# A change to a kernel

A Trainium2 kernel in raw Bass for eight cores. Each change is traced through the code before it is run; then its result is given, and at the end why.

## The inputs

From the reference program:

~~~python
D_MODEL = 1024
BATCH = 8
SEQ = 2048
DEPTH = 1
D_MIX = D_MODEL
FOX_HEADS = 8
FOX_HEAD_DIM = 64
FOX_WIDTH = FOX_HEADS * FOX_HEAD_DIM
MLSTM_HEADS = 4
MLSTM_HEAD_DIM = 128
MLSTM_WIDTH = MLSTM_HEADS * MLSTM_HEAD_DIM
MLSTM_CONV = 4
MLSTM_CHUNK = 64
Q_BLOCK = 128
IN_COLS = 3 * FOX_WIDTH + FOX_HEADS + 3 * MLSTM_WIDTH + 2 * MLSTM_HEADS + MLSTM_WIDTH
D_FF = 2816
FFN_CONV = 3
N_MOD = 6
EPS = 1e-6
def setup_inputs(seed: int = 0) -> dict:
    key = jax.random.key(seed)
    ks = jax.random.split(key, 24)
    f32 = jnp.float32
    nrm = lambda k, shape: jax.random.normal(k, shape, f32)
    x = nrm(ks[0], (BATCH, SEQ, D_MODEL))
    c = nrm(ks[1], (BATCH, D_MODEL))
    w_ada = nrm(ks[2], (DEPTH, D_MODEL, N_MOD * D_MODEL)) * (0.5 * D_MODEL ** -0.5)
    b_ada = 0.02 * nrm(ks[3], (DEPTH, N_MOD * D_MODEL))
    g_pre_mix = 1.0 + 0.05 * nrm(ks[4], (DEPTH, D_MODEL))
    g_post_mix = 1.0 + 0.05 * nrm(ks[5], (DEPTH, D_MODEL))
    w_in = nrm(ks[6], (DEPTH, D_MODEL, IN_COLS)) * D_MODEL ** -0.5
    b_gate = jnp.concatenate([
        3.0 + 0.5 * nrm(ks[7], (DEPTH, FOX_HEADS)),
        0.1 * nrm(ks[8], (DEPTH, MLSTM_HEADS)),
        3.0 + 0.5 * nrm(ks[9], (DEPTH, MLSTM_HEADS))],
        axis=-1)
    mlstm_conv_w = nrm(ks[10], (DEPTH, MLSTM_CONV, 2 * MLSTM_WIDTH)) * MLSTM_CONV ** -0.5
    mlstm_conv_b = 0.02 * nrm(ks[11], (DEPTH, 2 * MLSTM_WIDTH))
    g_mlstm_head = 1.0 + 0.05 * nrm(ks[12], (DEPTH, MLSTM_WIDTH))
    w_out = nrm(ks[13], (DEPTH, D_MIX, D_MODEL)) * D_MIX ** -0.5
    g_pre_ffn = 1.0 + 0.05 * nrm(ks[14], (DEPTH, D_MODEL))
    g_post_ffn = 1.0 + 0.05 * nrm(ks[15], (DEPTH, D_MODEL))
    w_up = nrm(ks[16], (DEPTH, D_MODEL, 2 * D_FF)) * D_MODEL ** -0.5
    ffn_conv_w = nrm(ks[17], (DEPTH, FFN_CONV, 2 * D_FF)) * FFN_CONV ** -0.5
    ffn_conv_b = 0.02 * nrm(ks[18], (DEPTH, 2 * D_FF))
    w_down = nrm(ks[19], (DEPTH, D_FF, D_MODEL)) * D_FF ** -0.5
    return {"x": x, "c": c, "w_ada": w_ada, "b_ada": b_ada, "g_pre_mix": g_pre_mix,
            "g_post_mix": g_post_mix, "w_in": w_in, "b_gate": b_gate, "mlstm_conv_w": mlstm_conv_w,
            "mlstm_conv_b": mlstm_conv_b, "g_mlstm_head": g_mlstm_head, "w_out": w_out,
            "g_pre_ffn": g_pre_ffn, "g_post_ffn": g_post_ffn, "w_up": w_up, "ffn_conv_w": ffn_conv_w,
            "ffn_conv_b": ffn_conv_b, "w_down": w_down}
~~~

## The kernel

This version passes the check below. Parts that the changes do not touch are left out, as marked.

~~~python
import math
from contextlib import ExitStack
import numpy as np
import concourse.bass as bass
import concourse.mybir as mybir
from concourse.bass_utils import run_bass_kernel_spmd
F32 = mybir.dt.float32
BF16 = mybir.dt.bfloat16
AF = mybir.ActivationFunctionType
ALU = mybir.AluOpType
NCORES = 8
SEQ = 2048
# ... lines 13 to 16 left out
NVA = 16 * 768
# ... lines 18 to 24 left out
C_MCW = 88
C_MCB = 120
C_GMH = 128
C_FCW = 132
# ... lines 29 to 31 left out
def build_nc(debug_taps=False):
# ... lines 33 to 48 left out
    pe, act, dve, pool, sp = nc.tensor, nc.scalar, nc.vector, nc.gpsimd, nc.sync
    def xblk(d, blk):
        return d.rearrange("(c p) t -> p c t", p=128)[:, :, blk * 512:(blk + 1) * 512]
    with ExitStack() as st:
        def sem(name):
            return st.enter_context(nc.semaphore(name))
        def sbt(stack, name, F, dt):
            return stack.enter_context(nc.sbuf_tensor("sb_" + name, [128, F], dt))
        def AP(t, F, off, dims, p0=0, npart=128):
            return bass.AP(t, p0 * F + off, [[F, npart]] + [list(d) for d in dims])
        PSALL = st.enter_context(nc.psum_tensor("ps", [128, 4096], F32))
        PS = [PSALL[:, i * 512:(i + 1) * 512] for i in range(8)]
# ... lines 61 to 63 left out
        onesD = sbt(st, "onesD", 128, BF16)
# ... lines 65 to 68 left out
        BIGA = sbt(st, "BIGA", 8 * 2048, BF16)
        AR = sbt(st, "AR", 8 * 2048, BF16)
        kcol = sbt(st, "kcol", 4, F32)
        BCE = sbt(st, "BCE", 1024, F32)
# ... lines 73 to 75 left out
        ident_b = cb[:, 0:128]
# ... lines 77 to 91 left out
        def end_stage():
            stages[0] += 1
            for e in (pe, act, dve, pool, sp):
                e.drain().then_inc(s_stage, 1)
                e.wait_ge(s_stage, 5 * stages[0])
        def hblk(c, blk):
            return BIGA[:, c * 2048 + blk * 512: c * 2048 + (blk + 1) * 512]
        MODJ = list(range(8, 16)) + list(range(8)) + list(range(16, 48))
        def pool_mod(s):
# ... lines 101 to 103 left out
            pool.dma_start(out=WA[s % 4][:], in_=d_wada[j * 128:(j + 1) * 128, :]).then_inc(s_wa[s % 4], 16)
        def pe_mod(s, bank):
            if s < 16:
                pe.wait_ge(s_wb[s // 2], 32)
                wt = WB[s]
            else:
                pe.wait_ge(s_wa[s % 4], 16 * (s // 4 - 3))
                wt = WA[s % 4][:]
# ... lines 112 to 114 left out
            for kc in range(8):
                i = pe.matmul(PS[bank][:, col:col + 1], wt[:, kc * 128:(kc + 1) * 128], cs_bf[:, kc:kc + 1],
                              start=(kc == 0), stop=(kc == 7))
            i.then_inc(s_modps, 1)
        def dve_mod(s, bank):
            j = MODJ[s]
            dve.wait_ge(s_modps, s + 1)
            dve.tensor_tensor(modT[:, j:j + 1], PS[bank][:, 0:1],
                              smalls[:, C_BADA + j:C_BADA + j + 1], ALU.add).then_inc(s_mod, 1)
        with ExitStack() as phB:
# ... lines 125 to 128 left out
            OTF = OT[:].bitcast(F32)
            XB = [OTF[:, i * 4096:(i + 1) * 4096] for i in range(2)]
# ... lines 131 to 136 left out
            def pool_wm(n):
                if n >= 4:
                    pool.wait_ge(s_mps, n - 3)
                ch = 8 + n % 8
                pool.dma_start(out=WM[n % 4], in_=d_wfm[ch * 128:(ch + 1) * 128, :]).then_inc(s_wm[n % 4], 16)
            with ExitStack() as ph:
                WA = [sbt(ph, f"wa{i}", 1024, BF16) for i in range(4)]
                GT = sbt(ph, "GT", 256, F32)
                GX = sbt(ph, "GX", 256, F32)
# ... lines 146 to 156 stand in the diff
                s_ln = sem("act_lnA")
                s_rstd = sem("act_rstdA")
                s_xn = sem("dve_xnA")
                s_h = sem("dve_hA")
# ... lines 161 to 170 stand in the diff
                s_k = sem("dve_k")
                s_vps = sem("pe_v")
                s_va = sem("act_va")
                s_gps = sem("pe_gates")
                s_g = sem("dve_gate_steps")
# ... lines 176 to 178 left out
                s_exp = sem("act_p")
# ... lines 180 to 195 left out
                    return PSALL[:, (g % 2) * 1024:(g % 2) * 1024 + 1024]
                def width(g):
                    return sum(t[2] for t in groups[g][2])
                def v_ones(h, j):
                    o = j * 768 + (h // 2) * 192 + (h % 2) * 64
# ... lines 201 to 207 stand in the diff
                PTA = sbt(ph, "ptf", 3 * 1024, BF16)
                RD = [BCE[:, i * 512:(i + 1) * 512] for i in range(2)]
# ... lines 210 to 227 stand in the diff
                    pool.memset(kcol[:, 2:3], 1.0).then_inc(s_const, 1)
                    for s in range(16):
                        pool.dma_start(out=WB[s], in_=d_wada[MODJ[s] * 128:(MODJ[s] + 1) * 128, :]).then_inc(s_wb[s // 2], 16)
                    pool.memset(onesD[:], 2.0 ** -10).then_inc(s_const, 1)
                    pool.memset(onesH[:], 2.0 ** -7).then_inc(s_const, 1)
                    for n, ch in enumerate((4, 0, 5, 1, 6, 2, 7, 3)):
                        pool.dma_start(out=W[ch], in_=d_wfm[ch * 128:(ch + 1) * 128, :]).then_inc(s_w[ch], 16)
# ... lines 235 to 242 stand in the diff
                    pool.wait_ge(s_qps, 16)
                    pool.wait_ge(s_kps, 16)
                    pool.wait_ge(s_vps, 16)
                    pool.wait_ge(s_gps, 4)
                    for n in range(4):
# ... lines 248 to 251 left out
                def sp_f():
                    sp.dma_start(out=smalls[:], in_=d_smalls).then_inc(s_small, 16)
                    for blk in range(4):
                        if blk == 1:
                            sp.wait_ge(s_w[0], 16)
                        if blk >= 2:
                            sp.wait_ge(s_h, 8 * (blk - 1))
# ... lines 259 to 273 stand in the diff
                                     allow_slow_non_contiguous=True).then_inc(s_bcw, 16)
# ... lines 275 to 281 stand in the diff
                    if n >= 4:
                        blk, s = (n - 4) // 12, (n - 4) % 12
                        if s >= 8:
                            pe.wait_ge(s_va, 4 * blk + s - 7)
                        elif s % 2 == 0:
                            pe.wait_ge(s_k, 2 * (4 * blk + s // 2 + 1))
                        else:
                            pe.wait_ge(s_qz, 2 * (4 * blk + s // 2 + 1))
                    return PS[n % 4]
                def pe_proj(blk, s):
                    bank = pe_bank(12 * blk + s)
                    if s < 8:
                        ch = s // 2 + (4 if s % 2 == 0 else 0)
                        if blk == 0:
                            pe.wait_ge(s_w[ch], 16)
                        for kc in range(8):
                            if s == 0:
                                pe.wait_ge(s_h, 8 * blk + kc + 1)
                            i = pe.matmul(bank, W[ch][:, kc * 128:(kc + 1) * 128], hblk(kc, blk),
                                          start=(kc == 0), stop=(kc == 7))
                        i.then_inc(s_kps if s % 2 == 0 else s_qps, 1)
                    else:
                        tt = blk * 4 + s - 8
                        if tt == 0:
                            pe.wait_ge(s_wtv, 16)
                        for kc in range(8):
                            i = pe.matmul(bank, BIGA[:, kc * 2048 + tt * 128: kc * 2048 + (tt + 1) * 128],
                                          WTV[:, kc * 528: kc * 528 + 512], start=(kc == 0), stop=(kc == 7))
                        i.then_inc(s_vps, 1)
                def pe_gates(blk):
                    if blk == 0:
                        pe.wait_ge(s_mod, 16)
                    for tt in range(blk * 4, blk * 4 + 4):
                        for kc in range(8):
                            i = pe.matmul(PS[6][:, tt * 16:(tt + 1) * 16],
                                          BIGA[:, kc * 2048 + tt * 128: kc * 2048 + (tt + 1) * 128],
                                          WTV[:, kc * 528 + 512: kc * 528 + 528], start=(kc == 0), stop=(kc == 7))
                    i.then_inc(s_gps, 1)
                def pe_f():
# ... lines 321 to 326 left out
                    for blk in range(4):
                        if blk == 3:
                            pe.wait_ge(s_h, 8 * (blk + 1))
                            pe_gates(3)
                        for s in range(12):
                            pe_proj(blk, s)
                            if blk < 3 and s == (7 if blk == 0 else 2):
                                pe_ssum(blk + 1)
                            if blk == 3 and s == 2:
                                pe.wait_ge(s_cf, 16)
                                pe.wait_ge(s_ga, 2)
# ... lines 338 to 351 stand in the diff
                        if g + 2 < len(groups):
                            pe_scores(g + 2)
                        pe_pv(g)
                        if mod_due(g):
                            pe_mod(16 + g // 3, 7)
                def pe_rows():
                    pe.wait_ge(s_cb, 16)
# ... lines 359 to 365 stand in the diff
                    h, b, tiles = groups[g]
# ... lines 367 to 372 stand in the diff
                                      QZ[:, h * 2048 + q_first + q0: h * 2048 + q_first + q0 + nq],
                                      start=True, stop=(not diag), skip_group_check=True)
                        if diag and j >= 4 * blocks[b][1]:
                            i = pe.matmul(scores(g)[:, off:off + 128], ident_b, trineg_b, start=False, stop=True,
                                          skip_group_check=True)
# ... lines 378 to 385 left out
                        i = pe.matmul(PS[4 + b % 3][:, q0:q0 + nq], v_ones(h, j), PT[g % 3][:, off:off + nq],
                                      start=(j == 0), stop=last, skip_group_check=True)
                        if last:
                            i.then_inc(s_o, 1)
                def act_square(blk):
# ... lines 391 to 397 stand in the diff
                        act.wait_ge(s_xn, 8 * blk)
                    act.activation(RSTD[:, 0:512], PS[4 + blk % 2], AF.Ln, bias=kcol[:, 0:1]).then_inc(s_ln, 1)
                    act.wait_ge(s_ln, blk + 1)
                    act.activation(RSTD[:, 0:512], RSTD[:, 0:512], AF.Exp, scale=-0.5).then_inc(s_rstd, 1)
                def act_q(blk, ch):
                    bank = PS[(12 * blk + 2 * ch + 1) % 4]
                    act.wait_ge(s_qps, 4 * blk + ch + 1)
                    for hh in range(2):
                        hq = 2 * ch + hh
                        act.activation(QZ[hh * 64:(hh + 1) * 64, hq * 2048 + blk * 512: hq * 2048 + (blk + 1) * 512],
                                       bank[hh * 64:(hh + 1) * 64, :], AF.Identity, scale=0.125).then_inc(s_qz, 1)
                def act_f():
# ... lines 410 to 414 left out
                    act.wait_ge(s_zero, 8)
                    for blk in range(4):
                        if blk in (1, 2):
                            act_square(blk + 1)
                        if blk == 3:
                            act.wait_ge(s_g, 2)
                            act.activation(SPc[:, 0:256], GX[:, 0:256], AF.Exp, scale=-1.0).then_inc(s_ga, 1)
                            act.wait_ge(s_ga, 1)
                            act.activation(SPc[:, 0:256], SPc[:, 0:256], AF.Ln, bias=kcol[:, 2:3]).then_inc(s_ga, 1)
                        act_q(blk, 0)
                        if blk in (1, 2):
                            act_rstd(blk + 1)
# ... lines 427 to 442 stand in the diff
                        act.wait_ge(s_s, g + 1)
                        act.activation(PT[g % 3][:, 0:width(g)], scores(g)[:, 0:width(g)], AF.Exp).then_inc(s_exp, 1)
                def dve_xn(blk, c):
                    dve.wait_ge(s_rstd, blk + 1)
                    xs = XB[blk % 2][:, c * 512:(c + 1) * 512]
                    dve.tensor_tensor(xs, xs, RSTD[:, 0:512], ALU.mult).then_inc(s_xn, 1)
                def dve_h(blk, c):
                    dve.wait_ge(s_xn, blk * 8 + c + 1)
                    dve.tensor_scalar(hblk(c, blk), XB[blk % 2][:, c * 512:(c + 1) * 512], der[:, c:c + 1], modT[:, c:c + 1],
                                      ALU.mult, ALU.add).then_inc(s_h, 1)
# ... lines 453 to 457 left out
                def dve_kcopy(blk, ch):
                    dve.wait_ge(s_kps, 4 * blk + ch + 1)
                    for hh in range(2):
                        hk = 2 * ch + hh
                        dve.tensor_copy(KZ[hh * 64:(hh + 1) * 64, hk * 2048 + blk * 512: hk * 2048 + (blk + 1) * 512],
                                        PS[(12 * blk + 2 * ch) % 4][hh * 64:(hh + 1) * 64, :]).then_inc(s_k, 1)
                def dve_gates1():
# ... lines 465 to 467 left out
                    dve.tensor_tensor(AP(GX, 256, 0, [[16, 16], [1, 16]]), AP(GT, 256, 0, [[16, 16], [1, 16]]),
                                      AP(smalls, NSM, C_BG, [[0, 16], [1, 16]]), ALU.add).then_inc(s_g, 1)
                    dve.memset(OFFS[:, 0:16], 0.0).then_inc(s_g, 1)
                def dve_gates2():
                    dve.wait_ge(s_gcum, 1)
                    for j in range(16):
                        dve.wait_ge(s_g, 3 + j)
                        dve.tensor_tensor(OFFS[:, (j + 1) * 16:(j + 2) * 16], PS[7][:, j * 16:(j + 1) * 16],
                                          OFFS[:, j * 16:(j + 1) * 16], ALU.add).then_inc(s_g, 1)
                    dve.wait_ge(s_g, 19)
# ... lines 478 to 484 stand in the diff
                    dve.tensor_tensor(r1, cs_f, hi, ALU.subtract).then_inc(s_g, 1)
                    dve.wait_ge(s_g, 22)
                    dve.tensor_copy(mid, r1).then_inc(s_g, 1)
                    dve.wait_ge(s_g, 23)
                    dve.tensor_tensor(lo, r1, mid, ALU.subtract).then_inc(s_g, 1)
                def dve_gates4():
                    dve.tensor_tensor(AP(AI, 64, 0, [[4, 16], [1, 4]]), AP(CS, 256, 12, [[16, 16], [1, 4]]),
                                      AP(GX, 256, 8, [[16, 16], [1, 4]]), ALU.add).then_inc(s_g, 1)
                def dve_der2():
                    dve.wait_ge(s_modps, 48)
                    dve.tensor_tensor(modT[:, 16:48], PS[7][:, 0:32], smalls[:, C_BADA + 16:C_BADA + 48],
                                      ALU.add).then_inc(s_der2, 1)
                    dve.wait_ge(s_der2, 1)
                    dve.tensor_tensor(der[:, 8:16], modT[:, 16:24], smalls[:, C_GOM:C_GOM + 8], ALU.mult).then_inc(s_der2, 1)
                    dve.scalar_tensor_tensor(der[:, 16:24], modT[:, 32:40], 1.0, smalls[:, C_GPF:C_GPF + 8],
                                             ALU.add, ALU.mult).then_inc(s_der2, 1)
                    dve.tensor_tensor(der[:, 24:32], modT[:, 40:48], smalls[:, C_GOF:C_GOF + 8], ALU.mult).then_inc(s_der2, 1)
                def dve_f():
# ... lines 503 to 509 stand in the diff
                            dve.wait_ge(s_mod, 8)
                            dve.scalar_tensor_tensor(der[:, 0:8], modT[:, 8:16], 1.0, smalls[:, C_GPM:C_GPM + 8],
                                                     ALU.add, ALU.mult).then_inc(s_der, 1)
                        if s >= 11 and s < 15:
# ... lines 514 to 538 left out
                        else:
                            dve_gates2()
                            dve_kcopy(blk, 2)
                            dve_kcopy(blk, 3)
                            dve_gates4()
                    for b, (h, qb) in enumerate(blocks):
                        c, p0, ob = h // 2, (h % 2) * 64, PS[4 + b % 3]
                        dve.wait_ge(s_o, b + 1)
                        dve.reciprocal(RD[b % 2][p0:p0 + 64, :], ob[64 - p0:128 - p0, :]).then_inc(s_rd, 1)
                        dve.wait_ge(s_rd, b + 1)
                        dve.tensor_tensor(OT[p0:p0 + 64, c * 2048 + qb * 512: c * 2048 + (qb + 1) * 512],
                                          ob[p0:p0 + 64, :], RD[b % 2][p0:p0 + 64, :], ALU.mult).then_inc(s_on, 1)
                        if b == 21:
                            dve_der2()
                pool_f()
                sp_f()
# ... lines 555 to 562 left out
            BC = [sbt(phB, f"BC{v}", 1024, F32) for v in range(3)] + [BCE]
            s_bc = sem("dma_bc_in")
            with ExitStack() as ph:
# ... lines 566 to 628 left out
                def bc4(t, F, c, inner):
                    return AP(t, F, c, [[1, 4], [0, inner]])
# ... lines 631 to 641 left out
                def pool_m():
# ... lines 643 to 647 left out
                    for i in range(3):
                        pool.memset(AP(V[i], 516, 128, [[129, 4], [1, 1]]), 1.0).then_inc(s_cinit, 1)
                    for half in range(2):
                        for i in range(8):
# ... lines 652 to 658 left out
                            pool.tensor_scalar(sg, sg, 0.5, 0.5, ALU.mult, ALU.add).then_inc(s_sg, 1)
# ... lines 660 to 695 left out
                def pool_wk(c):
                    if c >= 2:
                        pool.wait_ge(s_p, c - 1)
                    pool.tensor_tensor(h4(WK[c % 2][:]), AP(cf, 512, 128, [[0, 4], [1, 128]]), bc4(GE, 256, WG + c * 4, 128),
                                       ALU.mult).then_inc(s_wk, 1)
                def sp_m():
                    sp.dma_start(out=GMB[:], in_=bass.AP(d_gmh, 0, [[0, 128], [1, 512]])).then_inc(s_gmb, 16)
                    sp.wait_ge(s_bcw, 64)
                    sp.wait_ge(s_mps, 4)
                    for v in range(4):
                        sp.dma_start(out=BC[v][:], in_=bass.AP(d_bc, v * 1024, [[0, 128], [1, 1024]])).then_inc(s_bc, 16)
                def pe_qk(n):
# ... lines 708 to 717 left out
                    for b2 in range(2):
                        for kc in range(8):
                            i = pe.matmul(PS[2 * p + b2], WM[n % 4][:, kc * 128:(kc + 1) * 128], hblk(kc, 2 * half + b2),
                                          start=(kc == 0), stop=(kc == 7))
                    i.then_inc(s_mps, 1)
                def pe_o(t):
# ... lines 724 to 729 left out
                    for kc in range(8):
                        i = pe.matmul(PS[4 + t % 2], BIGA[:, kc * 2048 + t * 128: kc * 2048 + (t + 1) * 128],
                                      WTM[:, kc * 1024 + 512: (kc + 1) * 1024], start=(kc == 0), stop=(kc == 7))
                    i.then_inc(s_mops, 1)
                def pe_v(t):
                    if t:
                        pe.wait_ge(s_mv, t)
                    for kc in range(8):
                        i = pe.matmul(PS[0], BIGA[:, kc * 2048 + t * 128: kc * 2048 + (t + 1) * 128],
                                      WTM[:, kc * 1024: kc * 1024 + 512], start=(kc == 0), stop=(kc == 7))
                    i.then_inc(s_mvp, 1)
                def pe_yt(c):
# ... lines 742 to 744 left out
                    for h in range(4):
                        i = pe.matmul(PS[3].bitcast(BF16)[:, h * 128:(h + 1) * 128], Y[c % 2][:, h * 128:(h + 1) * 128], ident_b,
# ... lines 747 to 821 left out
                def pe_kt(c):
                    if c:
                        pe.wait_ge(s_kt, c)
                    for h in range(4):
                        i = pe.matmul(PS[2].bitcast(BF16)[:, h * 128:(h + 1) * 128],
                                      QKm[:, (4 + h) * 2048 + c * 128: (4 + h) * 2048 + (c + 1) * 128], ident_b,
                                      is_transpose=True)
                    i.then_inc(s_ktp, 1)
                def act_conv(n):
                    p, ch = n % 2, n % 8
# ... lines 832 to 834 left out
                    if n < 8:
                        act.activation(TAILS[:, ch * 3:(ch + 1) * 3], PSALL[:, 1024 * p + 1021: 1024 * p + 1024], AF.Copy)
                    act.activation(ACM[n % 3], PSALL[:, 1024 * p: 1024 * (p + 1)], AF.Identity,
                                   bias=smalls[:, C_MCB + ch: C_MCB + ch + 1],
                                   scale=smalls[:, C_MCW + ch * 4 + 3: C_MCW + ch * 4 + 4]).then_inc(s_macc, 1)
                def act_silu(n):
                    half, ch = n // 8, n % 8
                    act.wait_ge(s_mtap, tapcum(n + 1))
                    act.activation(QKm[:, ch * 2048 + half * 1024: ch * 2048 + (half + 1) * 1024], ACM[n % 3],
                                   AF.Silu).then_inc(s_qk, 1)
                def act_tanh(t):
# ... lines 846 to 848 left out
                    act.activation(SIG[t % 2], PS[4 + t % 2], AF.Tanh, scale=0.5).then_inc(s_sig, 1)
                def act_v(c):
# ... lines 851 to 853 left out
                    act.activation(AP(V[c % 3], 516, 0, [[129, 4], [1, 128]]), h4(PS[0]), AF.Copy).then_inc(s_mv, 1)
                def act_cb(c):
                    act.wait_ge(s_ct, c + 1)
                    act.activation(CB[c % 2][:], CT[:], AF.Copy).then_inc(s_cb2, 1)
                def act_sq(c):
# ... lines 859 to 861 left out
                    act.activation(SQ4[c % 2][:], PS[4 + c % 2], AF.Square, scale=128.0 ** -0.5).then_inc(s_sqm, 1)
                def act_r(c):
# ... lines 864 to 866 left out
                    act.activation(RR[:, c * 4:(c + 1) * 4], RR[:, c * 4:(c + 1) * 4], AF.Exp, scale=-0.5).then_inc(s_rr, 1)
                def act_ot(c):
                    act.wait_ge(s_ytp, c + 1)
                    act.activation(AP(OT, 16384, 4 * 2048 + c * 128, [[2048, 4], [1, 128]]),
                                   h4(PS[3].bitcast(BF16)[:, 0:512]), AF.Copy).then_inc(s_ot, 1)
                def act_m():
                    for half in range(2):
# ... lines 874 to 885 left out
                        if half == 0:
# ... lines 887 to 889 left out
                            act.activation(GE[:, 128:192], GARG[:, 128:192], AF.Exp, bias=kcol[:, 3:4], scale=2.0).then_inc(s_gca, 1)
# ... lines 891 to 909 left out
                def act_kt(c):
# ... lines 911 to 913 left out
                    act.activation(KT[c % 2][:], PS[2].bitcast(BF16)[:, 0:512], AF.Copy).then_inc(s_kt, 1)
                def dve_taps(n):
                    half, p, ch = n // 8, n % 2, n % 8
                    dve.wait_ge(s_macc, n + 1)
                    acc, base = ACM[n % 3], 1024 * p
                    for k in range(1, 4):
                        wcol = smalls[:, C_MCW + ch * 4 + 3 - k: C_MCW + ch * 4 + 4 - k]
                        if k > 1:
                            dve.wait_ge(s_mtap, tapcum(n) + (k - 1) * (2 if half else 1))
                        dve.scalar_tensor_tensor(acc[:, k:1024], PSALL[:, base: base + 1024 - k], wcol, acc[:, k:1024],
                                                 ALU.mult, ALU.add).then_inc(s_mtap, 1)
                        if half:
                            dve.scalar_tensor_tensor(acc[:, 0:k], TAILS[:, ch * 3 + 3 - k: ch * 3 + 3], wcol, acc[:, 0:k],
                                                     ALU.mult, ALU.add).then_inc(s_mtap, 1)
# ... lines 928 to 941 left out
                def dve_g_c():
# ... lines 943 to 947 left out
                    dve.tensor_tensor(GARG[:, 128:192].rearrange("p (c h) -> p c h", h=4),
                                      AP(CS, 256, 12, [[16, 16], [1, 4]]), AP(MB, 68, 4, [[4, 16], [1, 4]]),
# ... lines 950 to 958 left out
                def dve_norm_m(c):
# ... lines 960 to 965 left out
                    dve.tensor_reduce(SSQ[:, c4], h4(SQ4[c % 2][:]), mybir.AxisListType.X, ALU.add).then_inc(s_ssq, 1)
                    dve.wait_ge(s_ssq, c + 1)
                    dve.wait_ge(s_e2, 2 * (c + 1))
                    dve.tensor_tensor(RR[:, c4], SSQ[:, c4], E2[:, c4], ALU.add).then_inc(s_tt, 1)
                def dve_state(c):
# ... lines 971 to 974 left out
                    dve.tensor_tensor(h22(CT[:]), h22(CD[:]), AP(PSALL, 4096, 6 * 512, [[512, 2], [129, 2], [1, 129]]),
                                      ALU.add).then_inc(s_ct, 1)
# ... lines 977 to 1028 left out
            def pool_wu(w):
                ch = up_chunk(w)
                if w >= 4:
                    pool.wait_ge(s_ups, 4 * (w - 3))
                pool.dma_start(out=W[w % 4], in_=d_wup[ch * 128:(ch + 1) * 128, :]).then_inc(s_wu[w % 4], 16)
            with ExitStack() as ph:
                XT = [sbt(ph, f"xtC{i}", 1024, F32) for i in range(4)]
                X1 = [sbt(ph, f"x1C{i}", 1024, F32) for i in range(3)]
                H0 = [sbt(ph, f"h0C{i}", 1024, F32) for i in range(2)]
                HB = [sbt(ph, f"hbC{i}", 1024, BF16) for i in range(3)]
# ... lines 1039 to 1045 left out
                s_rs1 = sem("act_rstd1")
                s_xm = sem("dve_mix")
                s_x1 = sem("dve_x1")
                s_sq2 = sem("act_sq2")
                s_ln2 = sem("act_ln2")
# ... lines 1051 to 1057 stand in the diff
                    return d[t * 128:(t + 1) * 128, :]
                def pool_c():
# ... lines 1060 to 1066 stand in the diff
                        pool.tensor_tensor(HB[t % 3][:], H0[t % 2][:], BC[2][:], ALU.add).then_inc(s_hbp, 1)
                def sp_c():
                    for t in range(16):
                        if t >= 4:
                            sp.wait_ge(s_x1, t - 3)
                        sp.dma_start(out=XT[t % 4][:], in_=tile_rows(d_x, t)).then_inc(s_xt[t % 4], 16)
                        if t >= 4:
                            sp.dma_start(out=tile_rows(d_x1, t - 4), in_=X1[(t - 4) % 3][:]).then_inc(s_xs[(t - 4) % 3], 16)
                    for t in range(12, 16):
                        sp.wait_ge(s_x1, t + 1)
                        sp.dma_start(out=tile_rows(d_x1, t), in_=X1[t % 3][:]).then_inc(s_xs[t % 3], 16)
                    sp.wait_ge(s_xs[0], 16 * 6)
# ... lines 1079 to 1088 stand in the diff
                        ii = pe.matmul(PS[6 + t % 2].bitcast(BF16)[:, c * 128:(c + 1) * 128], HB[t % 3][:, c * 128:(c + 1) * 128],
                                       ident_b, is_transpose=True)
                    ii.then_inc(s_tp, 1)
                def pe_c():
                    for t in range(16 + 3):
                        if t < 16:
                            if t >= 3:
                                pe.wait_ge(s_xm, t - 2)
                            for kc in range(8):
                                if t == 0:
                                    pe.wait_ge(s_wo[kc], 16)
                                for hf in range(2):
                                    ii = pe.matmul(PS[2 * (t % 3) + hf], OT[:, kc * 2048 + t * 128: kc * 2048 + (t + 1) * 128],
                                                   WO[:, kc * 1024 + hf * 512: kc * 1024 + (hf + 1) * 512],
                                                   start=(kc == 0), stop=(kc == 7))
# ... lines 1104 to 1106 left out
                def act_c():
                    for t in range(16 + 3):
                        if t < 16:
                            act.wait_ge(s_ops, t + 1)
                            act.activation(JK[:], PSALL[:, 1024 * (t % 3): 1024 * (t % 3 + 1)], AF.Square, scale=1.0 / 32,
# ... lines 1112 to 1115 left out
                            act.activation(SS[:, 32 + t: 33 + t], SS[:, 32 + t: 33 + t], AF.Exp, scale=-0.5).then_inc(s_rs1, 1)
                        if 1 <= t < 17:
                            act.wait_ge(s_x1, t)
                            act.activation(JK[:], X1[(t - 1) % 3][:], AF.Square, scale=1.0 / 32,
# ... lines 1120 to 1123 left out
                            act.activation(SS[:, 47 + t: 48 + t], SS[:, 47 + t: 48 + t], AF.Exp, scale=-0.5).then_inc(s_rs2, 1)
                        if t >= 3:
                            act.wait_ge(s_tp, t - 2)
                            act.activation(AP(BIGA, 16384, (t - 3) * 128, [[2048, 8], [1, 128]]),
                                           PS[6 + (t - 3) % 2].bitcast(BF16), AF.Copy).then_inc(s_ht, 1)
                def dve_c():
                    for t in range(16 + 1):
                        if t < 16:
# ... lines 1132 to 1136 left out
                            dve.scalar_tensor_tensor(X1[t % 3][:], PSALL[:, 1024 * (t % 3): 1024 * (t % 3 + 1)],
                                                     SS[:, 32 + t: 33 + t], BC[0][:], ALU.mult, ALU.mult).then_inc(s_xm, 1)
                            dve.wait_ge(s_xm, t + 1)
                            dve.wait_ge(s_xt[t % 4], 16 * (t // 4 + 1))
                            dve.tensor_tensor(X1[t % 3][:], X1[t % 3][:], XT[t % 4][:], ALU.add).then_inc(s_x1, 1)
# ... lines 1142 to 1156 stand in the diff
                act_c()
                dve_c()
        with ExitStack() as ph:
            G = sbt(ph, "G", 22 * 2048, BF16)
            WD = sbt(ph, "wd", 22 * 1024, BF16)
            s_wd = sem("dma_wd")
            with ExitStack() as ph2:
                s_acc = sem("act_acc")
                s_tap = sem("dve_taps")
                s_silu_a = sem("act_silu_a")
                s_gg = sem("pool_g")
# ... lines 1168 to 1174 stand in the diff
                    for i in range(22):
                        if i < 20:
                            pool_wu(2 * i + 4)
                            pool_wu(2 * i + 5)
                        if i < 11:
# ... lines 1180 to 1186 left out
                def pe_u():
                    for w in range(44):
                        pe.wait_ge(s_wu[w % 4], 16 * (w // 4 + 1))
                        for blk in range(4):
# ... lines 1191 to 1195 left out
                            for kc in range(8):
                                ii = pe.matmul(PS[4 * (w % 2) + blk], W[w % 4][:, kc * 128:(kc + 1) * 128], hblk(kc, blk),
                                               start=(kc == 0), stop=(kc == 7))
                            ii.then_inc(s_ups, 1)
                def act_acc(w, hf):
                    ch, o = up_chunk(w), 2048 * (w % 2)
# ... lines 1202 to 1204 left out
                    act.activation(ACC[w % 3][:, hf * 1024:(hf + 1) * 1024], PSALL[:, o + hf * 1024: o + (hf + 1) * 1024],
                                   AF.Identity, bias=smalls[:, C_FCB + ch: C_FCB + ch + 1],
                                   scale=smalls[:, C_FCW + ch * 3 + 2: C_FCW + ch * 3 + 3]).then_inc(s_acc, 1)
# ... lines 1208 to 1216 left out
                def dve_u():
                    for w in range(44):
                        ch, o = up_chunk(w), 2048 * (w % 2)
                        for hf in range(2):
                            dve.wait_ge(s_acc, 2 * w + hf + 1)
                            for tap in (1, 0):
                                sh = 2 - tap
                                lo, hi = max(hf * 1024, sh), (hf + 1) * 1024
                                if tap == 0:
                                    dve.wait_ge(s_tap, 4 * w + 2 * hf + 1)
                                dve.scalar_tensor_tensor(
                                    ACC[w % 3][:, lo:hi], PSALL[:, o + lo - sh: o + hi - sh],
                                    smalls[:, C_FCW + ch * 3 + tap: C_FCW + ch * 3 + tap + 1], ACC[w % 3][:, lo:hi],
                                    ALU.mult, ALU.add).then_inc(s_tap, 1)
# ... lines 1231 to 1234 left out
            with ExitStack() as ph2:
                BIGF = BIGA[:].bitcast(F32)
                XT = [BIGF[:, i * 1024:(i + 1) * 1024] for i in range(3)]
                Y = [BIGF[:, (3 + i) * 1024:(4 + i) * 1024] for i in range(2)]
                JK = BIGA[:, 10240:11264]
# ... lines 1240 to 1248 left out
                def sp_store(t):
                    sp.wait_ge(s_xo, t + 1)
                    sp.dma_start(out=d_out[t * 128:(t + 1) * 128, :], in_=Y[t % 2]).then_inc(s_out[t % 2], 16)
                def sp_e():
                    sp.wait_ge(s_ups, 4 * 44)
                    for t in range(16):
                        if t >= 3:
                            sp_store(t - 3)
                        sp.dma_start(out=XT[t % 3], in_=d_x1[t * 128:(t + 1) * 128, :]).then_inc(s_xl[t % 3], 16)
                    for t in range(13, 16):
                        sp_store(t)
                    sp.wait_ge(s_out[0], 16 * 8)
                    sp.wait_ge(s_out[1], 16 * 8)
                def pe_down(t, kcs):
                    for kc in kcs:
                        for hf in range(2):
                            ii = pe.matmul(PS[2 * (t % 4) + hf], G[:, kc * 2048 + t * 128: kc * 2048 + (t + 1) * 128],
                                           WD[:, kc * 1024 + hf * 512: kc * 1024 + (hf + 1) * 512],
                                           start=(kc == 0), stop=(kc == 21))
# ... lines 1268 to 1283 left out
                def act_e():
                    for t in range(16):
                        act.wait_ge(s_dps, t + 1)
                        act.activation(JK, PSALL[:, 1024 * (t % 4): 1024 * (t % 4 + 1)], AF.Square, scale=1.0 / 32,
# ... lines 1288 to 1291 left out
                        act.activation(SS[:, 16 + t: 17 + t], SS[:, 16 + t: 17 + t], AF.Exp, scale=-0.5).then_inc(s_rse, 1)
                def dve_e():
                    for t in range(16):
# ... lines 1295 to 1297 left out
                        dve.scalar_tensor_tensor(Y[t % 2], PSALL[:, 1024 * (t % 4): 1024 * (t % 4 + 1)],
                                                 SS[:, 16 + t: 17 + t], BCE[:], ALU.mult, ALU.mult).then_inc(s_y, 1)
                        dve.wait_ge(s_y, t + 1)
                        dve.wait_ge(s_xl[t % 3], 16 * (t // 3 + 1))
                        dve.tensor_tensor(Y[t % 2], Y[t % 2], XT[t % 3], ALU.add).then_inc(s_xo, 1)
# ... lines 1303 to 1367 left out
~~~

## The check

Each version is built for the chip and then run in the instruction-level simulator with its race detector on. The run must end, and the outputs must be finite and agree with the reference within bounds. A version can fail by a data race, a semaphore race, a deadlock, NaN or inf, wrong values, a read of memory that it has not written, or a refusal by the build. The simulator fills memory that was never written with NaN and refuses most reads of bytes that still belong to an earlier tile.

## Change 1, to the kernel above

~~~diff
--- before.py
+++ after.py
@@ -146,11 +146,11 @@
                 SPc = sbt(ph, "SPc", 256, F32)
                 OFFS = sbt(ph, "OFFS", 17 * 16, F32)
                 R1 = GT[:, 0:128]
-                SPL = sbt(ph, "SPL", 384, BF16)
+                SPL = sbt(ph, "SPL", 16 * 72, BF16)
                 KZ = sbt(ph, "KZ", 8 * 2048, BF16)
                 QZ = AR
                 VA = sbt(ph, "VA", NVA, BF16)
-                WB = [KZ[:, i * 1024:(i + 1) * 1024] for i in range(16)]
+                WB = [VA[:, i * 1024:(i + 1) * 1024] for i in range(12)] + [WA[i][:] for i in range(4)]
                 s_xb = [sem(f"dma_xb{i}") for i in range(2)]
                 s_sq = sem("act_sqA")
                 s_ssum = sem("pe_ssumA")
@@ -161,10 +161,10 @@
                 s_wtv = sem("dma_wtv")
                 s_w = [sem(f"dma_wq{i}") for i in range(8)]
                 s_zero = sem("dve_qz_zero")
-                s_kz = sem("pool_kz_fixed_rows")
+                s_ones = sem("pool_va_ones")
                 s_rowps = sem("pe_cs_rows")
                 s_rows = sem("act_cs_rows")
-                s_aug = sem("dma_cs_rows")
+                s_aug = [sem(f"dma_cs_rows{i}") for i in range(2)]
                 s_qps = sem("pe_q")
                 s_kps = sem("pe_k")
                 s_qz = sem("act_qz")
@@ -201,7 +201,7 @@
                     return VA[:, o:o + 128]
                 ROWPS = PSALL[:, 2048:3072].bitcast(BF16)
                 with ExitStack() as phW:
-                    SQ = sbt(phW, "sqA", 4096, BF16)
+                    SQ = AP(BIGA, 16384, 3 * 512, [[2048, 8], [1, 512]])
                     RSTD = BCE
                     WTV = FW[:, 8192:12416]
                     W = [FW[:, i * 1024:(i + 1) * 1024] for i in range(8)]
@@ -210,18 +210,7 @@
                 ROWS = PTA[:, 0:2048]
                 PT = [PTA[:, i * 1024:(i + 1) * 1024] for i in range(3)]
                 KZF = KZ[:].bitcast(F32)
-                QZF = QZ[:].bitcast(F32)
-                def heads4(t, p0, n, parity):
-                    return t[p0:p0 + n, :].rearrange("p (c l) -> p c l", l=2048)[:, :, parity * 1024:(parity + 1) * 1024]
-                def pool_fixed_rows():
-                    n = 0
-                    for parity in range(2):
-                        pa = 64 - parity * 64
-                        for t, p0, cnt, v in ((KZF, pa, 64, 0.0), (KZF, pa, 3, BF16_ONE_PAIR), (QZF, pa + 32, 3, BF16_ONE_PAIR)):
-                            if n:
-                                pool.wait_ge(s_kz, n)
-                            pool.memset(heads4(t, p0, cnt, parity), v).then_inc(s_kz, 1)
-                            n += 1
+                VAF = VA[:].bitcast(F32).rearrange("p (n l) -> p n l", l=96)
                 def pool_f():
                     pool.memset(kcol[:, 0:1], EPS).then_inc(s_const, 1)
                     pool.memset(kcol[:, 1:2], -0.5 * math.log(128.0)).then_inc(s_const, 1)
@@ -235,8 +224,8 @@
                     pool.dma_start(out=WTV, in_=d_wtv).then_inc(s_wtv, 16)
                     pool.dma_start(out=cb[:], in_=d_consts).then_inc(s_cb, 16)
                     pool.wait_ge(s_modps, 16)
-                    pool.wait_ge(s_zero, 9)
-                    pool_fixed_rows()
+                    pool.wait_ge(s_h, 8)
+                    pool.memset(VAF[:, :, 32:64], BF16_ONE_PAIR).then_inc(s_ones, 1)
                     pool.wait_ge(s_va, 4)
                     for s in range(16, 20):
                         pool_mod(s)
@@ -259,15 +248,14 @@
                         sp.dma_start(out=XB[blk % 2].rearrange("p (c t) -> p c t", c=8),
                                      in_=xblk(d_xT, blk)).then_inc(s_xb[blk % 2], 16)
                     sp.dma_start(out=cf[:], in_=d_consts).then_inc(s_cf, 16)
-                    sp.wait_ge(s_kz, 6)
-                    sp.wait_ge(s_qz, 32)
+                    sp.wait_ge(s_zero, 18)
+                    sp.wait_ge(s_rows, 1)
                     for h in range(8):
                         pa = 64 - (h % 2) * 64
-                        if h == 0:
-                            sp.wait_ge(s_rows, 2)
-                        sp.dma_start(out=QZ[pa:pa + 3, h * 2048:(h + 1) * 2048], in_=ROWS[3 * h:3 * h + 3, :]).then_inc(s_aug, 16)
-                        sp.dma_start(out=KZ[pa + 32:pa + 35, h * 2048:(h + 1) * 2048],
-                                     in_=ROWS[32 + 3 * h:35 + 3 * h, :]).then_inc(s_aug, 16)
+                        sp.dma_start(out=QZ[pa:pa + 6, h * 2048:(h + 1) * 2048],
+                                     in_=ROWS[9 * h:9 * h + 6, :]).then_inc(s_aug[h // 2 > 0], 16)
+                        sp.dma_start(out=KZ[pa:pa + 6, h * 2048:(h + 1) * 2048],
+                                     in_=ROWS[9 * h + 3:9 * h + 9, :]).then_inc(s_aug[h // 2 > 0], 16)
                     sp.wait_ge(s_der2, 4)
                     for v, (src, c0) in enumerate([(der, 8), (der, 16), (modT, 24), (der, 24)]):
                         sp.dma_start(out=bass.AP(d_bc, v * 1024, [[1, 128], [128, 8]]), in_=src[:, c0:c0 + 8],
@@ -275,7 +263,7 @@
                 def pe_ssum(blk):
                     pe.wait_ge(s_sq, blk + 1)
                     for kc in range(8):
-                        i = pe.matmul(PS[4 + blk % 2], onesD[:, :], SQ[:, kc * 512:(kc + 1) * 512],
+                        i = pe.matmul(PS[4 + blk % 2], onesD[:, :], hblk(kc, 3),
                                       start=(kc == 0), stop=(kc == 7))
                     i.then_inc(s_ssum, 1)
                 def pe_bank(n):
@@ -338,14 +326,14 @@
                                 pe.wait_ge(s_g, 1)
                                 pe.matmul(PS[6][:, 0:256], tri_f, SPc[:, 0:256], start=True, stop=True)
                                 pe.matmul(PS[7][:, 0:256], ones_f, SPc[:, 0:256], start=True, stop=True).then_inc(s_gcum, 1)
-                            if blk == 3 and s == 7:
+                            if blk == 3 and s == 6:
                                 pe_rows()
                         if blk < 3:
                             pe_gates(blk)
                     pe.wait_ge(s_k, 32)
                     pe.wait_ge(s_qz, 32)
                     pe.wait_ge(s_va, 16)
-                    pe.wait_ge(s_aug, 256)
+                    pe.wait_ge(s_aug[0], 64)
                     for g in range(2):
                         pe_scores(g)
                     for g in range(len(groups)):
@@ -359,7 +347,7 @@
                     pe.wait_ge(s_g, G_END)
                     pe.wait_ge(s_ln, 4)
                     for tt in range(16):
-                        i = pe.matmul(ROWPS[0:24, tt * 128:(tt + 1) * 128], SPL[:, tt * 24:(tt + 1) * 24], ident_b,
+                        i = pe.matmul(ROWPS[0:72, tt * 128:(tt + 1) * 128], SPL[:, tt * 72:(tt + 1) * 72], ident_b,
                                       is_transpose=True)
                     i.then_inc(s_rowps, 1)
                 def pe_scores(g):
@@ -367,6 +355,8 @@
                     q_first = blocks[b][1] * 512
                     if g >= 2:
                         pe.wait_ge(s_exp, g - 1)
+                    if g == 40:
+                        pe.wait_ge(s_aug[1], 192)
                     for j, off, nq, q0 in tiles:
                         diag = (j * 128 == q_first + q0)
                         i = pe.matmul(scores(g)[:, off:off + nq], KZ[:, h * 2048 + j * 128: h * 2048 + (j + 1) * 128],
@@ -391,7 +381,7 @@
                     act.wait_ge(s_xb[blk % 2], 16 * (blk // 2 + 1))
                     if blk:
                         act.wait_ge(s_ssum, blk)
-                    act.activation(SQ[:, 0:4096], XB[blk % 2], AF.Square).then_inc(s_sq, 1)
+                    act.activation(SQ, XB[blk % 2].rearrange("p (c l) -> p c l", l=512), AF.Square).then_inc(s_sq, 1)
                 def act_rstd(blk):
                     act.wait_ge(s_ssum, blk + 1)
                     if blk:
@@ -427,16 +417,17 @@
                         act_q(blk, 1)
                         if blk == 0:
                             act_square(1)
-                        for ch in range(2, 4):
-                            act_q(blk, ch)
+                        act_q(blk, 2)
+                        if blk == 3:
+                            act.wait_ge(s_rowps, 1)
+                            act.activation(ROWS[0:72, :], ROWPS[0:72, :], AF.Copy).then_inc(s_rows, 1)
+                        act_q(blk, 3)
                         if blk == 0:
                             act_rstd(1)
-                        if blk == 3:
-                            act.wait_ge(s_rowps, 1)
-                            act.activation(ROWS[0:24, :], ROWPS[0:24, :], AF.Copy, scale=-1.0).then_inc(s_rows, 1)
-                            act.activation(ROWS[32:56, :], ROWPS[0:24, :], AF.Copy).then_inc(s_rows, 1)
                         for tt in range(blk * 4, blk * 4 + 4):
                             act.wait_ge(s_vps, tt + 1)
+                            if tt == 0:
+                                act.wait_ge(s_ones, 1)
                             act.activation(AP(VA, NVA, tt * 768, [[192, 4], [128, 2], [1, 64]]),
                                            AP(PSALL, 4096, (tt % 4) * 512, [[128, 4], [64, 2], [1, 64]]), AF.Copy).then_inc(s_va, 1)
                     for g in range(len(groups)):
@@ -478,7 +469,7 @@
                     dve.tensor_tensor(CS[:, 0:256], PS[6][:, 0:256], OFFS[:, 0:256], ALU.add).then_inc(s_g, 1)
                     cs_f = AP(CS, 256, 0, [[16, 16], [1, 8]])
                     r1 = R1.rearrange("p (t h) -> p t h", h=8)
-                    hi, mid, lo = [AP(SPL, 384, r, [[24, 16], [3, 8]]) for r in range(3)]
+                    hi, mid, lo = [AP(SPL, 1152, 3 + r, [[72, 16], [9, 8]]) for r in range(3)]
                     dve.wait_ge(s_g, 20)
                     dve.tensor_copy(hi, cs_f).then_inc(s_g, 1)
                     dve.wait_ge(s_g, 21)
@@ -503,7 +494,11 @@
                     dve.wait_ge(s_small, 16)
                     for hq in range(8):
                         dve.memset(QZ[:, hq * 2048:(hq + 1) * 2048].bitcast(F32), 0.0).then_inc(s_zero, 1)
-                    dve.memset(AP(VA, NVA, 64, [[192, 64], [1, 64]]), 1.0).then_inc(s_zero, 1)
+                    for hq in range(8):
+                        dve.memset(KZF[:, hq * 1024:(hq + 1) * 1024], 0.0).then_inc(s_zero, 1)
+                    spl = SPL[:].rearrange("p (n l) -> p n l", l=9)
+                    dve.memset(spl[:, :, 0:3], 1.0).then_inc(s_zero, 1)
+                    dve.memset(spl[:, :, 6:9], -1.0).then_inc(s_zero, 1)
                     for s in range(16):
                         dve_mod(s, 6 + (s % 2))
                         if s == 8:
@@ -1051,7 +1046,6 @@
                 s_rs2 = sem("act_rstd2")
                 s_h0 = sem("dve_h0")
                 s_hbp = sem("pool_hb")
-                s_hbd = sem("dve_hb")
                 s_tp = sem("pe_htrans")
                 s_ht = sem("act_ht")
                 def tile_rows(d, t):
@@ -1060,7 +1054,7 @@
                     for w in range(4):
                         pool_wu(w)
                     pool.wait_ge(s_bc, 64)
-                    for t in range(0, 16, 2):
+                    for t in range(16):
                         pool.wait_ge(s_h0, t + 1)
                         if t >= 3:
                             pool.wait_ge(s_tp, t - 2)
@@ -1079,10 +1073,7 @@
                     sp.wait_ge(s_xs[1], 16 * 5)
                     sp.wait_ge(s_xs[2], 16 * 5)
                 def pe_htrans(t):
-                    if t % 2 == 0:
-                        pe.wait_ge(s_hbp, t // 2 + 1)
-                    else:
-                        pe.wait_ge(s_hbd, t // 2 + 1)
+                    pe.wait_ge(s_hbp, t + 1)
                     if t >= 2:
                         pe.wait_ge(s_ht, t - 1)
                     for c in range(8):
@@ -1142,15 +1133,10 @@
                         if t >= 1:
                             u = t - 1
                             dve.wait_ge(s_rs2, u + 1)
-                            if u >= 2 and u % 2 == 0:
-                                dve.wait_ge(s_hbp, u // 2)
+                            if u >= 2:
+                                dve.wait_ge(s_hbp, u - 1)
                             dve.scalar_tensor_tensor(H0[u % 2][:], X1[u % 3][:], SS[:, 48 + u: 49 + u], BC[1][:], ALU.mult,
                                                      ALU.mult).then_inc(s_h0, 1)
-                            if u % 2 == 1:
-                                dve.wait_ge(s_h0, u + 1)
-                                if u >= 3:
-                                    dve.wait_ge(s_tp, u - 2)
-                                dve.tensor_tensor(HB[u % 3][:], H0[u % 2][:], BC[2][:], ALU.add).then_inc(s_hbd, 1)
                 pool_c()
                 sp_c()
                 pe_c()
@@ -1168,7 +1154,7 @@
                 def pool_u():
                     pool.wait_ge(s_tp, 16)
                     pool.wait_ge(s_ht, 16)
-                    pool.wait_ge(s_hbd, 8)
+                    pool.wait_ge(s_hbp, 16)
                     pool.wait_ge(s_xs[0], 16 * 6)
                     pool.wait_ge(s_xs[1], 16 * 5)
                     pool.wait_ge(s_xs[2], 16 * 5)
~~~

### Trace

1. The diff in order.
   - SPL grows from 384 to 1152 columns. WB moves from KZ to VA[0:12288] plus WA[0..3].
   - s_kz becomes s_ones, and s_aug becomes two semaphores.
   - SQ becomes the block-3 columns of BIGA.
   - pool_fixed_rows goes; VAF is a float view of VA, and Pool writes the ones in VA after `s_h` 8.
   - SP waits on `s_zero` 18 and `s_rows` 1, and its copies take six rows each.
   - pe_ssum reads `hblk(kc, 3)`. pe_rows moves to s == 6 and has 72 output rows. PE waits `s_aug[0]` 64, then `s_aug[1]` 192 at g == 40.
   - ACT makes one ROWS copy, between act_q 2 and act_q 3, and waits `s_ones` at tt 0.
   - hi/mid/lo use stride 9. DVE clears KZ and fills the constant columns of SPL.
   - Phase C: all HB adds go to Pool, s_hbd goes, and the waits are renumbered.

2. WB in VA. NVA = 12288 = 12 * 1024, so slices 0 to 11 fill VA and 12 to 15 are WA[0..3], which is defined above it. Is VA overwritten while weights are still read? Pool's `memset(VAF[:, :, 32:64])` follows `pool.wait_ge(s_modps, 16)`, reached after the sixteenth mod matmul group. ACT's first VA write waits `s_ones` 1. pool_mod(16) reuses WA[0] after the same s_modps wait, and pe_mod(16) waits 16*(4-3) = 16 on s_wa[0], which the WB loads do not touch. The old DVE memset of VA is gone, so nothing early clobbers WB. Closed.

3. The ones. The float view is 6144 = 64 * 96 wide. Float columns 32:64 are bf16 columns 64:128 of each 192, the same places as the removed `AP(VA, NVA, 64, [[192, 64], [1, 64]])`. ACT writes 0:64 and 128:192, which are disjoint. Does Pool's wait for `s_h` 8 close a cycle? Block 0 of h needs mods 0 to 15 and XB block 0; those loads were issued by Pool and SP before. ACT's wait at tt 0 comes after act_q of block 0, which needs h and W. No cycle.

4. SQ in BIGA. act_square(blk) writes 8 runs of 512 at stride 2048, offset 1536, which is exactly hblk(c, 3). ACT waits `s_ssum` blk before rewriting; PE reads after `s_sq` blk+1. The real h(3) is written by dve_h(3, c), after s_xn, after s_rstd 4, after ssum(3) has incremented s_ssum to 4. Projections of block 3 read after s_h 32. Input and output both have shape [128, 8, 512]. Order holds.

5. KZ and SPL set-up. DVE issues 8 + 8 + 2 = 18 s_zero increments, the number SP awaits. KZ halves are then rewritten by dve_kcopy, behind s_kps, which is behind s_h, a later DVE result; the Trainium skill calls VectorE's queue strict FIFO. SPL columns 0:3 and 6:9 of each 9 hold 1 and -1, and hi/mid/lo sit at 3, 4, 5: disjoint and all written before `s_g` G_END.

6. Values. QZ takes rows 9h..9h+5, that is 1, 1, 1, hi, mid, lo; KZ takes rows 9h+3..9h+8, that is hi, mid, lo, -1, -1, -1. The products sum to cs_k - cs_q, as the old rows did. The last head reads up to row 71, inside 72. The target rows pa..pa+5 lie in the half that act_q and dve_kcopy do not write for that head, so dropping the wait on s_qz 32 loses nothing.

7. pe_rows after s == 6. PE projection 42 uses bank 2 and waits s_k 28, kcopy(3, 1). pe_rows then waits on gates2, which DVE runs before kcopy 2 and 3. ACT waits s_rowps after act_q(3, 2), whose projection s = 5 precedes. Projection 43 needs s_qz 28, from act_q(3, 1). ROWPS covers banks 4 and 5, whose last ssum use is covered by `s_ln` 4. No deadlock here.

8. The split of s_aug. h = 0 and 1 give 4 DMAs, 64, on s_aug[0]; h = 2..7 give 12, 192, on s_aug[1]. A head has about 2 + 4 + 6 + 8 = 20 groups of at most 1024 columns, so g = 40 fits head 2's start if blocks run head by head; the building of groups is left out. The destinations in QZ and KZ are thus guarded. The sources need the same question: who may overwrite ROWS before the twelve later DMAs have read it?

9. `ROWS = PTA[:, 0:2048]` and `PT = [PTA[:, i * 1024:(i + 1) * 1024] for i in range(3)]`, so PT[0] and PT[1] are the same bytes as ROWS. ACT's loop writes `PT[g % 3][:, 0:width(g)]` across all 128 partitions, rows 0 to 71 included. Its only wait is `act.wait_ge(s_s, g + 1)`. For g = 0, PE raises s_s in pe_scores(0), after `pe.wait_ge(s_aug[0], 64)` and the waits on s_k, s_qz and s_va. None of these covers s_aug[1]. The removed line `pe.wait_ge(s_aug, 256)` covered all sixteen reads.

10. Could issue order on SP help? The copies for h = 2..7 are issued after those of h = 0 and 1, so 64 on s_aug[0] says nothing about their reads; the later copies may still be queued. The Trainium skill states that DMAs from one issuing engine do not complete in FIFO order, and only the full count on the semaphore shows that data has landed. Exp 0 writes PT[0] and exp 1 writes PT[1], both before PE's wait at g = 40. The DMAs of heads 2 to 7 read ROWS columns 0:2048 on rows 18 to 71. Writer and reader are unordered, on printed lines with nothing left out between the ACT loop header and its wait. In time they are likely to overlap as well: twelve DMAs follow the first four, and scores need little time. If the write lands first, the heads would also get exponentials as their gate rows.

11. Phase C. Pool now does each t, waits s_h0 t+1, and s_tp t-2 from t = 3 for HB[t % 3]. At t = 3, s_tp 1 frees HB[0]. DVE at u = 2 waits s_hbp 1, freeing H0[0]; at u = 15 it waits 14. pe_htrans(t) waits s_hbp t+1, ending at 16, the same value pool_u awaits. SBUF grows by 1536 bytes a partition for SPL, while the 8192-byte SQ leaves. Sound.

12. Weighing: the moves of WB, SQ and HB are ordered, and the new augmentation rows compute the same bias. The unordered pair is ACT's first two exp writes into PTA against SP's source reads for heads 2 to 7. It holds on every schedule as a missing order, and the race detector should report it before any output comparison. The forecast is a data race.

Verdict before the run: it fails with a data race (chance of passing: 4 in 100).

### Result

The version failed with a data race.

~~~text
RaceCondition: Single-core race (core 0)
WRITE(sb_ptf) without proper synchronization with prior op READ(sb_ptf) that updates dma_cs_rows1 to 16, but this WRITE only waited on dma_cs_rows1 >= 0. The prior op is SDMA packets on HWDGE queue of SP (qSPDynamicHW) engines 0,1,2,3,4,5 (#10 on engine 0).
Prior Instruction I-162 :  SP DMACopy out=[dt.bfloat16@sb_AR_set+1052672:[[16384, 6], [1, 2048]]] in=[dt.bfloat16@sb_ptf_set+55296:[[3072, 6], [1, 2048]]] queue=qSPDynamicHW mode=Copy oob_is_err=True cce_op=AluOpType.bypass single_packet=False ant_dge_precooked=False  update:S[dma_cs_rows1]+=16
Current Instruction I-2528 : ACT Activation out=[dt.bfloat16@sb_ptf_set:[[3072, 128], [1, 896]]] in=[dt.float32@ps_set:[[4096, 128], [1, 896]], 0, 1, 0] func=ActivationFunctionType.Exp  update:S[act_p]++1
~~~

## Trying a fix

Steps 9 and 10 found this fault. I-162 is SP's copy for h = 2: 55296 / 3072 is row 18. Its `dma_cs_rows1` is `s_aug[1]`. I-2528 is ACT's first exponential, 896 columns into PT[0], inside ROWS. A repair can separate the two storages, so early scores stay; OT columns from 8192 are idle then.

~~~diff
--- before.py
+++ after.py
@@ -208,5 +208,5 @@
                 PTA = sbt(ph, "ptf", 3 * 1024, BF16)
                 RD = [BCE[:, i * 512:(i + 1) * 512] for i in range(2)]
-                ROWS = PTA[:, 0:2048]
+                ROWS = OT[:, 8192:10240]
                 PT = [PTA[:, i * 1024:(i + 1) * 1024] for i in range(3)]
                 KZF = KZ[:].bitcast(F32)
~~~

PT no longer shares bytes with ROWS, and no tensor grows. The new bytes are the start of XB[1]: `pe_rows` runs after PE's wait for `s_h` 32, so its last readers are done. Attention writes OT only below column 8192, and `act_ot` comes much later, behind PE's wait for 192. The risk is a left-out line that uses these columns, likely none, since WM seems to lie in FW, or a second fault hidden until now, such as a wrong g = 40. Chance of passing: 85 in 100.

The patched version passed the check.

In the simulator the race detector reported nothing once ROWS and PT were separate bytes; no run on a chip is shown. The patch cures the fault, adds no wait and keeps the deferred `pe.wait_ge(s_aug[1], 192)`. That OT columns from 8192 are idle, that WM lies in FW and that I-2528 is the first exponential rest partly on left-out lines. The pass supports the first, in that no use of those columns conflicted in the simulator; it shows neither where WM lies nor which exponential I-2528 is.

## Why change 1 failed

A buffer may be rewritten only by a write that is ordered after its earlier reads. In this kernel, for ACT's write after SP's copy had read the bytes, that order had to come from the copies' completion count on `s_aug[1]`, which covers a copy's source as well as its destination. It follows from the code and the message. Before the change, PE's `pe.wait_ge(s_aug, 256)` ahead of the first scores held every exp back behind all sixteen copies. A chip can be harmed too: late copies could carry exponentials.

The trace in hindsight. Steps 8, 9 and 10 decided it: step 8 asked who may overwrite ROWS before the twelve later copies have read it, step 9 found the shared bytes with only `s_s` awaited, and step 10 ruled out SP's issue order as a guard.

Step 8's 20 groups per head rested on the left-out building of groups; the finding does not need it. The trace named no second fault, and the patched version's pass supports, in the simulator, its closing of the WB, SQ, SPL and HB moves and the wait at g == 40.

To carry over. When one wait on DMA completions is split and part of it deferred, list what the old wait protected on the source side as well as the destination, including every other name that shares the source's bytes.
